# A change to a kernel

A Trainium2 kernel in Tile for eight cores. Each change is traced through the code before it is run; then its result is given, and at the end why.

## The inputs

From the reference program:

~~~python
D_MODEL = 1024
BATCH = 1
SEQ = 1024
DEPTH = 2
CHUNK = 64
N_A = max(1, DEPTH // 2)
N_B = DEPTH - N_A
GDN_HEADS = 8
GDN_HEAD_DIM = 128
GDN_WIDTH = GDN_HEADS * GDN_HEAD_DIM
CONV_WIDTH = 4
SB_HEADS = 16
SB_HEAD_DIM = 64
SB_WIDTH = SB_HEADS * SB_HEAD_DIM
Q_BLOCK = 128
EPS = 1e-6
kernel_name = "yoco_gdn_stickbreaking_trunk"
_drawn_inputs = setup_float32
def setup_float32(seed: int = 0) -> dict:
    key = jax.random.key(0)
    ks = jax.random.split(key, 24)
    D = D_MODEL
    nrm = lambda k, shape, s: jax.random.normal(k, shape, jnp.float32) * s
    dt = jnp.exp(jax.random.uniform(ks[8], (N_A, GDN_HEADS), minval=np.log(1e-3), maxval=np.log(1e-1)))
    return {
        "x": nrm(ks[0], (BATCH, SEQ, D), 1.0),
        "c": nrm(ks[1], (BATCH, D), 1.0),
        "norm_g": 1.0 + nrm(ks[2], (DEPTH, D), 0.02),
        "w_ada": nrm(ks[3], (DEPTH, D, 3 * D), 0.5 * D ** -0.5),
        "b_ada": nrm(ks[4], (DEPTH, 3 * D), 0.02),
        "w_in_a": nrm(ks[5], (N_A, D, 4 * GDN_WIDTH + 2 * GDN_HEADS), D ** -0.5),
        "conv_w_a": nrm(ks[6], (N_A, CONV_WIDTH, 3 * GDN_WIDTH), CONV_WIDTH ** -0.5),
        "a_log_a": jnp.log(jax.random.uniform(ks[7], (N_A, GDN_HEADS), minval=1.0, maxval=16.0)),
        "dt_bias_a": dt + jnp.log(-jnp.expm1(-dt)),
        "o_gain_a": 1.0 + nrm(ks[9], (N_A, GDN_HEAD_DIM), 0.02),
        "w_out_a": nrm(ks[10], (N_A, GDN_WIDTH, D), GDN_WIDTH ** -0.5),
        "kv_norm_g": 1.0 + nrm(ks[11], (D,), 0.02),
        "w_ada_kv": nrm(ks[12], (D, 2 * D), 0.5 * D ** -0.5),
        "b_ada_kv": nrm(ks[13], (2 * D,), 0.02),
        "w_kv": nrm(ks[14], (D, 2 * SB_WIDTH), D ** -0.5),
        "k_gain": 1.0 + nrm(ks[15], (SB_HEAD_DIM,), 0.02),
        "w_in_b": nrm(ks[16], (N_B, D, 2 * SB_WIDTH), D ** -0.5),
        "q_gain_b": 1.0 + nrm(ks[17], (N_B, SB_HEAD_DIM), 0.02),
        "w_out_b": nrm(ks[18], (N_B, SB_WIDTH, D), SB_WIDTH ** -0.5),
    }
def setup_float32(seed=0):
    import zlib
    import numpy as np
    out = dict(_drawn_inputs(seed))
    spreads = {}
    factors = {'norm_g': 7.725,
     'b_ada': 2.929,
     'o_gain_a': 8.0,
     'kv_norm_g': 8.0,
     'b_ada_kv': 8.0,
     'k_gain': 8.0,
     'q_gain_b': 8.0}
    for name, (base, spread) in spreads.items():
        noise = np.random.default_rng([zlib.crc32(name.encode()), seed]).standard_normal(out[name].shape)
        drawn = base * np.exp(spread * noise) if base else spread * noise
        out[name] = __import__('jax').numpy.asarray(drawn.astype(out[name].dtype))
    for name, factor in factors.items():
        out[name] = (out[name] * factor).astype(out[name].dtype)
    return out
def setup_inputs():
    return {k: jnp.asarray(v).astype(jnp.bfloat16) for k, v in setup_float32(0).items()}
~~~

## The kernel

This version passes the check below.

~~~python
from concourse import mybir
import concourse.bass as bass
ACT = mybir.ActivationFunctionType
OP = mybir.AluOpType
AX = mybir.AxisListType
ET_ = mybir.EngineType
BF = mybir.dt.bfloat16
HF = mybir.dt.float16
F32 = mybir.dt.float32
G8 = [list(range(8))]
AXES = ("core_a", "core_b", "hbm")
def input_shard_spec():
    return {
        "w_ada": (None, None, AXES),
        "w_ada_kv": (None, AXES),
        "a_log_a": (None, AXES),
        "dt_bias_a": (None, AXES),
    }
def kernel(tc, ins, outs):
    nc = tc.nc
    with tc.manual_schedule(engines={ET_.PE, ET_.SP}):
        body(tc, nc, ins, outs)
def run_interleaved(main, fill, n=1):
    for _ in main:
        for _ in range(n):
            next(fill, None)
    for _ in fill:
        pass
def body(tc, nc, ins, outs):
    V, S, P, T, Y = nc.vector, nc.scalar, nc.gpsimd, nc.tensor, nc.sync
    out = outs[0]
    pools = {}
    def open_pool(name, **kw):
        cm = tc.sbuf_pool(name=name, **kw)
        pools[name] = cm
        return cm.__enter__()
    def close_pool(name):
        pools.pop(name).__exit__(None, None, None)
    sb = open_pool("sb", bufs=1)
    wk = open_pool("wk", bufs=2)
    pp_cm = tc.psum_pool(name="ps", bufs=8)
    pp = pp_cm.__enter__()
    pa = open_pool("pa", bufs=1)
    def bank(dt=F32, n=None):
        return pp.tile([128, n or (512 if dt == F32 else 1024)], dt, name="b", tag="b")
    def t_(shape, dt, name, tag=None, pool=None, at=None):
        if at is None:
            return (pool or sb).tile(shape, dt, name=name, tag=tag or name)
        return pa.tile(shape, dt, name=name, tag=tag or name, offset=at)
    def flat(ap):
        return ap.rearrange("p a b -> p (a b)")
    def after(ins_, dep, reason):
        tc.add_manual_dep(ins_.ins, dep.ins.name, mybir.DependencyInfo(mybir.DependencyClass.Sync, mybir.DependencyReason.DATA), reason=reason)
    O_X = 0
    O_H = O_X + 16384
    O_W = O_H + 16384
    O_A0 = O_W + 8256
    O_PRE = O_A0 + 6144
    O_ACT = O_PRE + 6336
    O_DG = O_ACT + 6144
    O_ET = O_DG + 3072
    O_M1 = O_ET + 4096
    O_STG = O_M1 + 10240
    O_G0 = O_STG + 6144
    O_TH = O_G0 + 2048
    x = ins["x"]
    def rows(ap):
        return ap.rearrange("(a b) -> a b", b=128)
    start = tc.manual_schedule(engines={ET_.PE, ET_.SP, ET_.Pool, ET_.DVE, ET_.Activation})
    start.__enter__()
    RC = t_([8, 128], BF, "RC", at=O_PRE + 4096)
    Y.dma_start(out=RC[:], in_=rows(ins["c"][0, :]))
    wada_src = ins["w_ada"].rearrange("l (k p) c -> p k l c", p=128)
    wada0 = t_([128, 8, 384], BF, "wada0", at=O_A0)
    Y.dma_start(out=wada0[:], in_=wada_src[:, :, 0, :])
    R0 = t_([32, 128], BF, "R0", at=O_PRE + 4352)
    Y.dma_start(out=R0[0:24, :], in_=rows(ins["b_ada"][0, :]))
    Y.dma_start(out=R0[24:32, :], in_=rows(ins["norm_g"][0, :]))
    pid = Y.partition_id()
    xown = t_([128, 1024], BF, "xown")
    Y.dma_start(out=xown[:], in_=x[0, bass.ds(pid * 128, 128), :])
    xt = [t_([128, 1024], BF, f"x{i}", at=O_X + 2048 * i) for i in range(8)]
    def load_x(i):
        return Y.dma_start(out=xt[i][:], in_=x[0, 128 * i : 128 * i + 128, :])
    for i in range(4):
        load_x(i)
    zer = t_([128, 512], BF, "zer", at=O_PRE + 2048 * 3)
    V.memset(zer[:], 0.0)
    def warm(n, w=512, src=None):
        wb = bank()
        z = zer if src is None else src
        for _ in range(n):
            T.matmul(wb[:, 0:w], lhsT=z[:, 0:128], rhs=z[:, 0:w], start=True, stop=True)
    mod0 = t_([128, 8, 4], F32, "mod0")
    cc0 = tc.collective(replica_groups=G8, shared_outs=[mod0[:]], sems=1)
    cc = cc0.__enter__()
    warm(6)
    idn = t_([128, 128], BF, "idn")
    P.memset(idn[:], 0.0)
    P.affine_select(out=idn[:], in_=idn[:], pattern=[[-1, 128]], compare_op=OP.not_equal, fill=1.0, base=0, channel_multiplier=1)
    idh = t_([128, 128], HF, "idh")
    V.tensor_copy(idh[:], idn[:])
    mhalf = t_([128, 16], F32, "mhalf")
    P.memset(mhalf[:], -0.5)
    ones = t_([128, 128], BF, "ones")
    P.memset(ones[:], 1.0)
    U = t_([128, 128], BF, "U")
    P.affine_select(out=U[:], in_=ones[:], pattern=[[1, 128]], compare_op=OP.is_ge, fill=0.0, base=0, channel_multiplier=-1)
    NU = t_([128, 128], BF, "NU")
    P.tensor_scalar(NU[:], U[:], -1.0, None, OP.mult)
    SU = t_([128, 128], HF, "SU")
    P.affine_select(out=SU[:], in_=ones[:], pattern=[[1, 128]], compare_op=OP.is_ge, fill=0.0, base=-1, channel_multiplier=-1)
    z1 = wk.tile([128, 128], BF, name="dgt", tag="dgt", bufs=4)
    P.memset(z1[:], 0.0)
    mpos = t_([128, 128], BF, "mpos")
    P.affine_select(out=mpos[:], in_=z1[:], pattern=[[1, 128]], compare_op=OP.is_ge, fill=1e30, base=0, channel_multiplier=-1)
    mkeep = t_([128, 128], BF, "mkeep")
    P.affine_select(out=mkeep[:], in_=z1[:], pattern=[[-1, 128]], compare_op=OP.is_ge, fill=-1e9, base=-1, channel_multiplier=1)
    masks = {}
    def make_mask(b_):
        m = wk.tile([128, 64], HF, name="mw", tag="mw")
        n2 = 64 // b_
        P.memset(m[:], 1.0)
        mv = m[:].rearrange("p (g j) -> p g j", j=b_)
        P.affine_select(out=mv, in_=mv, pattern=[[-2 * b_, n2], [0, b_]], compare_op=OP.is_ge, fill=0.0, base=-b_, channel_multiplier=1)
        P.affine_select(out=mv, in_=mv, pattern=[[2 * b_, n2], [0, b_]], compare_op=OP.is_ge, fill=0.0, base=2 * b_ - 1, channel_multiplier=-1)
        m4 = t_([128, 256], HF, f"mm{b_}")
        P.tensor_copy(m4[:].rearrange("p (a b) -> p a b", a=4), m[:].unsqueeze(1).to_broadcast([128, 4, 64]))
        masks[b_] = m4
    rc = bank(BF)
    T.transpose(rc[:, 0:8], RC[:], idn[0:8, 0:8])
    thc = t_([128, 8], F32, "thc")
    S.activation(thc[:], rc[:, 0:8], ACT.Tanh, scale=0.5)
    ca = t_([128, 8], HF, "ca")
    V.scalar_tensor_tensor(ca[:], thc[:], 1.0, rc[:, 0:8], OP.add, OP.mult)
    warm(8)
    mp = bank()
    for j in range(3):
        for k in range(8):
            T.matmul(mp[:, j : j + 1], lhsT=wada0[:, k, 128 * j : 128 * j + 128], rhs=ca[:, k : k + 1], start=(k == 0), stop=(k == 7))
    LV = (1, 2, 4, 8, 16, 32, 64)
    ev = t_([128, 7], F32, "ev")
    for l, b_ in enumerate(LV):
        V.reduce_sum(ev[:, l : l + 1], idn[:].rearrange("p (g h j) -> p g h j", h=2, j=b_)[:, :, 0, :], AX.XY)
    Ys = [t_([128, 4, 128], HF, f"Y{h}") for h in range(2)]
    for h in range(2):
        V.memset(Ys[h][:], 0.0)
    dt32 = t_([128, 2], F32, "dt32")
    xs = [t_([128, 1024], HF, f"xs{i}", at=O_STG + 2048 * i if i < 3 else O_M1 + 2048 * (i - 3)) for i in range(8)]
    def rsqrt_(o, i_, scale):
        n = i_.shape[1]
        P.tensor_scalar(o, i_, scale, 1e-6, OP.mult, OP.add)
        P.tensor_tensor(o, o, mhalf[:, 0:n], OP.pow)
    mod0s = t_([128, 4], F32, "mod0s")
    ssx = t_([128, 3], F32, "ssx")
    jx = [t_([128, 512], BF, f"jx{i}", at=O_PRE + 1024 * i) for i in range(2)]
    S.activation(jx[0][:], xown[:, 0:512], ACT.Square, accum_out=ssx[:, 0:1])
    V.scalar_tensor_tensor(jx[1][:], xown[:, 512:1024], 1.0, xown[:, 512:1024], OP.mult, OP.mult, accum_out=ssx[:, 1:2])
    rs_op = P.tensor_tensor(ssx[:, 2:3], ssx[:, 0:1], ssx[:, 1:2], OP.add)
    rsqrt_(mod0s[:, 3:4], ssx[:, 2:3], 1.0 / 1024)
    V.tensor_scalar(mod0s[:, 0:3], mp[:, 0:3], 0.5, None, OP.mult)
    (r,) = cc.sems
    cc.remote_dma_broadcast_einops(mod0[:], mod0s[:], remote_sem=r, repeat="R p f -> S p R f")
    cc.wait_inc(r, 16, acquire=[mod0[:]])
    cc0.__exit__(None, None, None)
    trig0 = cc.last_trigger
    def behind(d, dep=None):
        after(d, trig0 if dep is None else dep, "behind a send")
    for i in range(4, 8):
        behind(load_x(i), rs_op)
    wz = t_([128, 8, 130], BF, "wz", at=O_W)
    wq3 = [t_([128, 8, 128], BF, f"wq{q}", at=O_W + 2112 + 2048 * q) for q in range(3)]
    wina = ins["w_in_a"][0, :, :].rearrange("(k p) c -> p k c", p=128)
    RCW = t_([12, 128], BF, "RCW")
    cw = ins["conv_w_a"][0, :, :]
    for qi in (1, 0, 2):
        behind(Y.dma_start(out=RCW[4 * qi : 4 * qi + 4, :], in_=cw[:, bass.ds(pid * 128 + 1024 * qi, 128)]))
    dtf = t_([128, 2], BF, "sc2")
    behind(Y.dma_start(out=dtf[:, 0:1], in_=ins["a_log_a"][0:1, 0:1].to_broadcast([128, 1])))
    behind(Y.dma_start(out=dtf[:, 1:2], in_=ins["dt_bias_a"][0:1, 0:1].to_broadcast([128, 1])))
    for j in range(2):
        behind(Y.dma_start(out=wz[:, :, 128 + j : 129 + j], in_=wina[:, :, bass.ds(pid + 4096 + 8 * j, 1)]))
    behind(Y.dma_start(out=wz[:, :, 0:128], in_=wina[:, :, bass.ds(pid * 128 + 3072, 128)]))
    for q in (1, 0, 2):
        behind(Y.dma_start(out=wq3[q][:], in_=wina[:, :, bass.ds(pid * 128 + 1024 * q, 128)]))
    rp0 = bank(BF)
    T.transpose(rp0[:, 0:32], R0[:], idn[0:32, 0:32])
    RT0 = t_([128, 32], F32, "RT0")
    V.tensor_copy(RT0[:], rp0[:, 0:32])
    warm(4)
    rsx = mod0[:, :, 3]
    m0 = t_([128, 24], F32, "m0")
    sc0 = t_([128, 8], F32, "sc0")
    def scale_x(i, eng):
        if eng is S:
            S.activation(xs[i][:], xt[i][:], ACT.Copy, scale=mod0[:, i, 3:4])
            return
        eng.tensor_scalar(xs[i][:], xt[i][:], mod0[:, i, 3:4], None, OP.mult)
    for b_ in LV:
        make_mask(b_)
    scale_x(0, V)
    scale_x(1, S)
    scale_x(2, V)
    V.tensor_tensor(m0[:].rearrange("p (r j) -> p r j", j=3), mod0[:, :, 0:3], RT0[:, 0:24].rearrange("p (r j) -> p r j", j=3), OP.add)
    V.scalar_tensor_tensor(sc0[:], m0[:, 8:16], 1.0, RT0[:, 24:32], OP.add, OP.mult)
    scale_x(4, V)
    scale_x(3, S)
    hT = [[t_([128, 512], HF, f"hT{k}_{hh}", at=O_H + 8192 * hh + 1024 * k) for k in range(8)] for hh in range(2)]
    def trans_x(hh):
        bs = [bank(HF) for _ in range(4)]
        for i in range(4):
            for k in range(8):
                c0 = 512 * (k % 2) + 128 * i
                T.transpose(bs[k // 2][:, c0 : c0 + 128], xs[4 * hh + i][:, 128 * k : 128 * k + 128], idh[:])
            if hh == 0:
                warm(1)
        return bs
    def evac_x(hh, b, g, eng):
        for k in (2 * g, 2 * g + 1):
            src = b[:, 512 * (k % 2) : 512 * (k % 2) + 512]
            if eng is S:
                S.activation(hT[hh][k][:], src, ACT.Identity, scale=sc0[:, k : k + 1], bias=m0[:, k : k + 1])
            else:
                V.tensor_scalar(hT[hh][k][:], src, sc0[:, k : k + 1], m0[:, k : k + 1], OP.mult, OP.add)
    bx0 = trans_x(0)
    evac_x(0, bx0[0], 0, S)
    evac_x(0, bx0[1], 1, S)
    evac_x(0, bx0[2], 2, V)
    scale_x(5, V)
    evac_x(0, bx0[3], 3, V)
    scale_x(6, V)
    scale_x(7, V)
    bx1 = trans_x(1)
    rpc = bank(BF)
    T.transpose(rpc[:, 0:12], RCW[:], idn[0:12, 0:12])
    RTC = t_([128, 12], F32, "RTC")
    V.tensor_copy(RTC[:], rpc[:, 0:12])
    V.tensor_copy(dt32[:], dtf[:])
    ea = t_([128, 1], F32, "ea")
    S.activation(ea[:], dt32[:, 0:1], ACT.Exp)
    evac_x(1, bx1[0], 0, V)
    evac_x(1, bx1[3], 3, S)
    evac_x(1, bx1[1], 1, V)
    evac_x(1, bx1[2], 2, V)
    R = t_([64, 128], BF, "R")
    P.memset(R[:], 0.0)
    behind(Y.dma_start(out=R[0:24, :], in_=rows(ins["b_ada"][1, :])))
    behind(Y.dma_start(out=R[24:40, :], in_=rows(ins["b_ada_kv"])))
    behind(Y.dma_start(out=R[40:48, :], in_=rows(ins["norm_g"][1, :])))
    behind(Y.dma_start(out=R[48:56, :], in_=rows(ins["kv_norm_g"])))
    for j in range(2):
        behind(Y.dma_start(out=R[56:57, 64 * j : 64 * j + 64], in_=ins["k_gain"].rearrange("(o a) -> o a", o=1)))
        behind(Y.dma_start(out=R[57:58, 64 * j : 64 * j + 64], in_=ins["q_gain_b"][0:1, :]))
    behind(Y.dma_start(out=R[58:59, :], in_=ins["o_gain_a"][0:1, :]))
    wada1 = t_([128, 8, 384], BF, "wada1", at=O_M1)
    behind(Y.dma_start(out=wada1[:], in_=wada_src[:, :, 1, :]))
    wadk = t_([128, 8, 256], BF, "wadk", at=O_M1 + 6144)
    behind(Y.dma_start(out=wadk[:], in_=ins["w_ada_kv"].rearrange("(k p) c -> p k c", p=128)))
    dcv = [t_([128, 4, 128], HF, f"dcv{q}", at=O_DG + 1024 * q) for q in range(3)]
    def taps(q):
        for j in range(4):
            P.tensor_scalar(dcv[q][:, j, :], idn[:], RTC[:, 4 * q + j : 4 * q + j + 1], None, OP.mult)
    taps(1)
    gates = [t_([128, 1024], HF, "gate0", at=O_G0), t_([128, 1024], HF, "gate1", at=O_ET)]
    def gate_gen(gi, mm, eng):
        for hh in range(2):
            b = bank()
            for i in range(4):
                k = 4 * hh + i
                dgt = wk.tile([128, 128], HF, name="dgt", tag="dgt", bufs=4)
                eng.tensor_scalar(dgt[:], idn[:], mm[:, 16 + k : 17 + k], None, OP.mult)
                T.matmul(b[:, 128 * i : 128 * i + 128], lhsT=ones[:], rhs=dgt[:], start=True, stop=True)
            S.copy(gates[gi][:, 512 * hh : 512 * hh + 512], b[:])
            yield
    Xs, XTs = [], []
    for h in range(2):
        for nm, l in (("X", Xs), ("XT", XTs)):
            t = t_([128, 4, 128], HF, f"{nm}s{h}", at=O_X + 12288 + 2048 * (nm == "X") + 1024 * h)
            V.tensor_copy(t[:], idh[:].unsqueeze(1).to_broadcast([128, 4, 128]))
            l.append(t)
    pre = [[t_([128, 515], HF, f"pre{qi}_{hh}", at=O_PRE + 1056 * (3 * hh + qi)) for qi in range(3)] for hh in range(2)]
    act = [[t_([128, 512], HF, f"act{qi}_{hh}", at=O_ACT + 1024 * (3 * hh + qi)) for qi in range(3)] for hh in range(2)]
    for q in range(3):
        V.memset(pre[0][q][:, 0:3], 0.0)
    zs = t_([128, 8, 128], HF, "zs", at=O_A0 + 4096)
    zab = t_([128, 8, 2], F32, "zab")
    zbanks = {}
    def th_tile(n=512):
        return wk.tile([128, n], F32, name="th", tag="th")
    def zab_proj(hh):
        for i2 in range(2):
            b = bank()
            for i in range(2):
                c0 = 128 * (2 * i2 + i)
                for k in range(8):
                    T.matmul(b[:, 130 * i : 130 * i + 130], lhsT=hT[hh][k][:, c0 : c0 + 128], rhs=wz[:, k, :], start=(k == 0), stop=(k == 7))
            b3 = b[:, 0:260].rearrange("p (a c) -> p a c", c=130)
            t0 = 4 * hh + 2 * i2
            V.tensor_copy(zab[:, t0 : t0 + 2, :], b3[:, :, 128:130])
            zbanks[t0] = b3
    def zsilu(t0):
        b3 = zbanks.pop(t0)[:, :, 0:128]
        th = th_tile(256)
        t3 = th[:].rearrange("p (a c) -> p a c", a=2)
        S.activation(t3, b3, ACT.Tanh, scale=0.5)
        V.scalar_tensor_tensor(zs[:, t0 : t0 + 2, :], t3, 1.0, b3, OP.add, OP.mult)
    def proj(hh, qi, eng):
        b = bank()
        for k in range(8):
            T.matmul(b[:], lhsT=wq3[qi][:, k, :], rhs=hT[hh][k][:], start=(k == 0), stop=(k == 7))
            if k % 2 == 1:
                yield
        (S.copy if eng is S else V.tensor_copy)(pre[hh][qi][:, 3:515], b[:])
        if hh == 0:
            P.tensor_copy(pre[1][qi][:, 0:3], pre[0][qi][:, 512:515])
    def conv(hh, qi):
        b = bank()
        for j in range(4):
            T.matmul(b[:], lhsT=dcv[qi][:, j, :], rhs=pre[hh][qi][:, j : j + 512], start=(j == 0), stop=(j == 3))
            if j % 2 == 1:
                yield
        th = th_tile()
        S.activation(th[:], b[:], ACT.Tanh, scale=0.5)
        yield
        V.scalar_tensor_tensor(act[hh][qi][:], th[:], 1.0, b[:], OP.add, OP.mult)
    def run(g):
        for _ in g:
            pass
    beta = t_([128, 8], F32, "beta")
    ya = t_([128, 8], F32, "ya")
    zab_proj(0)
    zsilu(0)
    zsilu(2)
    run(proj(0, 1, S))
    gg = gate_gen(0, m0, P)
    zab_proj(1)
    S.activation(ya[:], zab[:, :, 1], ACT.Softplus, bias=dt32[:, 1:2])
    ghi = t_([128, 8], BF, "ghi")
    V.tensor_scalar(ghi[:], ya[:], ea[:, 0:1], None, OP.mult)
    glo = t_([128, 8], BF, "glo")
    V.scalar_tensor_tensor(glo[:], ya[:], ea[:, 0:1], ghi[:], OP.mult, OP.subtract)
    S.activation(beta[:], zab[:, :, 0], ACT.Tanh, scale=0.5)
    P.tensor_scalar(beta[:], beta[:], 0.5, 0.5, OP.mult, OP.add)
    k1 = proj(1, 1, V)
    run(k1)
    k0c = conv(0, 1)
    run(k0c)
    b = bank()
    T.matmul(b[:, 0:8], lhsT=U[:], rhs=ghi[:], start=True, stop=False)
    T.matmul(b[:, 0:8], lhsT=U[:], rhs=glo[:], start=False, stop=True)
    T.matmul(b[:, 8:16], lhsT=ones[:], rhs=ghi[:], start=True, stop=False)
    T.matmul(b[:, 8:16], lhsT=ones[:], rhs=glo[:], start=False, stop=True)
    eg2 = t_([128, 16], F32, "eg2")
    S.activation(eg2[:], b[:, 0:16], ACT.Exp, scale=-1.0)
    eg, egl = eg2[:, 0:8], eg2[:, 8:16]
    gc = t_([128, 8], F32, "gc")
    V.tensor_copy(gc[:], b[:, 0:8])
    kd0 = t_([128, 8], F32, "kd0")
    V.tensor_sub(kd0[:], gc[:], b[:, 8:16])
    S.activation(kd0[:], kd0[:], ACT.Exp)
    ET = [t_([128, 4, 128], HF, f"ET{h}", at=O_ET + 1024 * h) for h in range(2)]
    ETs = [t_([128, 4, 128], HF, f"ETs{h}", at=O_ET + 2048 + 1024 * h) for h in range(2)]
    def decay(h):
        b = bank()
        for i in range(4):
            n = 4 * h + i
            o = b[:, 128 * i : 128 * i + 128]
            hi, lo = ghi[:, n : n + 1].to_broadcast([128, 128]), glo[:, n : n + 1].to_broadcast([128, 128])
            T.matmul(o, lhsT=hi, rhs=U[:], start=True, stop=False)
            T.matmul(o, lhsT=lo, rhs=U[:], start=False, stop=False)
            T.matmul(o, lhsT=NU[:], rhs=hi, start=False, stop=False)
            T.matmul(o, lhsT=NU[:], rhs=lo, start=False, stop=False)
            T.matmul(o, lhsT=idn[:], rhs=mpos[:], start=False, stop=True)
        S.activation(flat(ET[h][:]), b[:], ACT.Exp, scale=-1.0)
        V.tensor_tensor(ETs[h][:], ET[h][:], SU[:].unsqueeze(1).to_broadcast([128, 4, 128]), OP.mult)
    decay(0)
    next(gg, None)
    next(gg, None)
    next(gg, None)
    taps(0)
    taps(2)
    k1c = conv(1, 1)
    run(k1c)
    ss = t_([128, 16], F32, "ss")
    nb2 = t_([128, 8], F32, "nb2")
    rk = t_([128, 8], F32, "rk")
    ik = t_([128, 8], F32, "ik")
    brk = t_([128, 8], F32, "brk")
    nbrk = t_([128, 8], F32, "nbrk")
    kd = t_([128, 8], F32, "kd")
    HT = {}
    for j, nm in enumerate(("NT", "ke", "kdec", "Qd", "attT", "dM")):
        HT[nm] = [t_([128, 4, 128], HF, f"{nm}{h}", at=O_X + 2048 * j + 1024 * h) for h in range(2)]
    HT["vb"] = [t_([128, 4, 128], HF, f"vb{h}", at=O_A0 + 1024 * h) for h in range(2)]
    for j, nm in enumerate(("u", "wn", "MT", "QT", "og")):
        HT[nm] = [t_([128, 4, 128], HF, f"{nm}{h}", at=O_H + 2048 * j + 1024 * h) for h in range(2)]
    Sb = [t_([128, 128], HF, f"Sb{n}", at=O_A0 + 2048 + 256 * n) for n in range(8)]
    ogT = t_([128, 8, 128], HF, "ogT", at=O_PRE)
    so = t_([128, 8], F32, "so")
    e2 = t_([128, 8], F32, "e2")
    fr = t_([128, 8], F32, "fr")
    RT = t_([128, 64], F32, "RT")
    def bc(ap, n=4):
        return ap.unsqueeze(2).to_broadcast([128, n, 128])
    def v4(b):
        return b[:, 0:512].rearrange("p (a b) -> p a b", a=4)
    def sumsq(h, qi, eng):
        a_ = act[h][qi]
        sq = wk.tile([128, 512], HF, name="sq", tag="sq")
        eng.tensor_tensor(sq[:], a_[:], a_[:], OP.mult)
        b = bank(n=8)
        for i in range(4):
            T.matmul(b[:, i : i + 1], lhsT=sq[:, 128 * i : 128 * i + 128], rhs=ones[:, 0:1], start=True, stop=True)
        o = 8 * (qi == 0) + 4 * h
        V.tensor_scalar(ss[:, o : o + 4], b[:, 0:4], 4e-6, None, OP.add)
    def gram(h):
        c4 = slice(4 * h, 4 * h + 4)
        ak = act[h][1]
        b = bank()
        for i in range(4):
            T.matmul(b[:, 128 * i : 128 * i + 128], lhsT=ak[:, 128 * i : 128 * i + 128], rhs=ak[:, 128 * i : 128 * i + 128], start=True, stop=True)
        sumsq(h, 1, V)
        V.reciprocal(nb2[:, c4], ss[:, c4])
        V.scalar_tensor_tensor(nb2[:, c4], nb2[:, c4], -1.0, beta[:, c4], OP.mult, OP.mult)
        for i in range(4):
            V.scalar_tensor_tensor(HT["NT"][h][:, i, :], b[:, 128 * i : 128 * i + 128], nb2[:, 4 * h + i : 4 * h + i + 1], ETs[h][:, i, :], OP.mult, OP.mult)
        P.tensor_tensor(rk[:, c4], ss[:, c4], mhalf[:, 0:4], OP.pow)
        P.tensor_tensor(ik[:, c4], ss[:, c4], rk[:, c4], OP.mult)
        P.tensor_scalar(ik[:, c4], ik[:, c4], 0.5, None, OP.mult)
        P.tensor_tensor(brk[:, c4], beta[:, c4], rk[:, c4], OP.mult)
        P.tensor_scalar(nbrk[:, c4], brk[:, c4], -1.0, None, OP.mult)
        P.tensor_tensor(kd[:, c4], kd0[:, c4], rk[:, c4], OP.mult)
    def trans4(a_):
        b = bank(HF, n=512)
        for i in range(4):
            T.transpose(b[:, 128 * i : 128 * i + 128], a_[:, 128 * i : 128 * i + 128], idh[:])
        return v4(b)
    def scale4(dst, src, sc, h):
        for i in range(4):
            S.activation(dst[:, i, :], src[:, i, :], ACT.Copy, scale=sc[:, 4 * h + i : 4 * h + i + 1])
    def prep_k(h):
        c4 = slice(4 * h, 4 * h + 4)
        bk = trans4(act[h][1])
        yield
        scale4(HT["ke"][h], bk, eg, h)
        V.tensor_tensor(HT["kdec"][h][:], bk, bc(kd[:, c4]), OP.mult)
        for i in range(4):
            P.tensor_scalar(HT["dM"][h][:, i, :], idh[:], egl[:, 4 * h + i : 4 * h + i + 1], None, OP.mult)
        yield
    def prep_v(h):
        c4 = slice(4 * h, 4 * h + 4)
        bv = trans4(act[h][2])
        yield
        V.tensor_tensor(HT["vb"][h][:], bv, bc(ik[:, c4]), OP.mult)
    def prep_q(h):
        c4 = slice(4 * h, 4 * h + 4)
        aq, ak, av = act[h]
        b = bank()
        for i in range(4):
            T.matmul(b[:, 128 * i : 128 * i + 128], lhsT=ak[:, 128 * i : 128 * i + 128], rhs=aq[:, 128 * i : 128 * i + 128], start=True, stop=True)
        yield
        for i in range(4):
            V.scalar_tensor_tensor(HT["attT"][h][:, i, :], b[:, 128 * i : 128 * i + 128], rk[:, 4 * h + i : 4 * h + i + 1], ET[h][:, i, :], OP.mult, OP.mult)
        bq = trans4(aq)
        yield
        scale4(HT["Qd"][h], bq, eg, h)
        yield
        sumsq(h, 0, V)
        V.tensor_scalar(e2[:, c4], ss[:, 8 + 4 * h : 12 + 4 * h], 4.0 * 128 * 1e-6, None, OP.mult)
    def cols(t, lb, par):
        return t.rearrange("p a (g h j) -> p (a g) h j", h=2, j=lb)[:, :, par, :]
    def cols1(t, lb, par):
        return t.rearrange("p (g h j) -> p g h j", h=2, j=lb)[:, :, par, :]
    def solve_level(h, l):
        lb = LV[l]
        NT, X, XT = HT["NT"][h], Xs[h], XTs[h]
        b = bank(n=256)
        for i in range(4):
            T.matmul(b[:, 64 * i : 64 * i + 64], lhsT=NT[:, i, :], rhs=cols1(X[:, i, :], lb, 0), start=True, stop=True)
        Yt = Ys[h]
        V.tensor_tensor(cols(Yt[:], lb, 0), b[:].rearrange("p (g j) -> p g j", j=lb), masks[lb][:].rearrange("p (g j) -> p g j", j=lb), OP.mult)
        yield
        b2 = bank(n=256)
        for i in range(4):
            T.matmul(b2[:, 64 * i : 64 * i + 64], lhsT=Yt[:, i, :], rhs=cols1(XT[:, i, :], lb, 1), start=True, stop=True)
        if lb < 64:
            b3 = bank(n=256)
            for i in range(4):
                o = b3[:, 64 * i : 64 * i + 64]
                T.matmul(o, lhsT=idh[:], rhs=cols1(X[:, i, :], lb, 0), start=True, stop=False)
                T.matmul(o, lhsT=XT[:, i, :], rhs=cols1(Yt[:, i, :], lb, 0), start=False, stop=True)
        xo_ = cols(XT[:], lb, 1)
        V.scalar_tensor_tensor(xo_, b2[:].rearrange("p (g j) -> p g j", j=lb), ev[:, l : l + 1], xo_, OP.mult, OP.add)
        if lb < 64:
            S.copy(cols(X[:], lb, 0), b3[:].rearrange("p (g j) -> p g j", j=lb))
        yield
    def post(h):
        c4 = slice(4 * h, 4 * h + 4)
        XT = XTs[h]
        ke, vb, kdec, Qd, attT, dM = (HT[n][h] for n in ("ke", "vb", "kdec", "Qd", "attT", "dM"))
        u, wn, MT, QT = (HT[n][h] for n in ("u", "wn", "MT", "QT"))
        b = bank()
        for i in range(4):
            T.matmul(b[:, 128 * i : 128 * i + 128], lhsT=XT[:, i, :], rhs=ke[:, i, :], start=True, stop=True)
        V.tensor_tensor(wn[:], v4(b), bc(nbrk[:, c4]), OP.mult)
        b = bank()
        for i in range(4):
            T.matmul(b[:, 128 * i : 128 * i + 128], lhsT=XT[:, i, :], rhs=vb[:, i, :], start=True, stop=True)
        scale4(u, v4(b), brk, h)
        yield
        b = bank()
        for i in range(4):
            o = b[:, 128 * i : 128 * i + 128]
            T.matmul(o, lhsT=idh[:], rhs=dM[:, i, :], start=True, stop=False)
            T.matmul(o, lhsT=wn[:, i, :], rhs=kdec[:, i, :], start=False, stop=True)
        V.tensor_copy(flat(MT[:]), b[:])
        b = bank()
        for i in range(4):
            o = b[:, 128 * i : 128 * i + 128]
            T.matmul(o, lhsT=Qd[:, i, :], rhs=idh[:], start=True, stop=False)
            T.matmul(o, lhsT=wn[:, i, :], rhs=attT[:, i, :], start=False, stop=True)
        S.copy(flat(QT[:]), b[:])
        yield
    obs = {}
    def out_block(n):
        h, i = n // 4, n % 4
        attT, u, QT = (HT[nm][h] for nm in ("attT", "u", "QT"))
        ob = bank(n=128)
        T.matmul(ob[:], lhsT=attT[:, i, :], rhs=u[:, i, :], start=True, stop=(n == 0))
        if n > 0:
            T.matmul(ob[:], lhsT=QT[:, i, :], rhs=Sb[n][:], start=False, stop=True)
        j = wk.tile([128, 128], BF, name="jo", tag="jo")
        S.activation(j[:], ob[:], ACT.Square, scale=(4.0 / 128) ** 0.5, accum_out=so[:, n : n + 1])
        obs[n] = ob
    def out_scale(n):
        c2 = slice(n - 1, n + 1)
        P.tensor_tensor(fr[:, c2], so[:, c2], e2[:, c2], OP.add)
        P.tensor_tensor(fr[:, c2], fr[:, c2], mhalf[:, 0:2], OP.pow)
    def out_gate(n):
        for m in (n - 1, n):
            V.scalar_tensor_tensor(HT["og"][m // 4][:, m % 4, :], obs.pop(m)[:], fr[:, m : m + 1], zs[:, m, :], OP.mult, OP.mult)
    def out_trans(n):
        tb = bank(HF, n=256)
        for j, m in enumerate((n - 1, n)):
            T.transpose(tb[:, 128 * j : 128 * j + 128], HT["og"][m // 4][:, m % 4, :], idh[:])
        S.activation(flat(ogT[:, n - 1 : n + 1, :]), tb[:], ACT.Copy, scale=RT[:, 58:59])
    def scan():
        for n in range(8):
            h, i = n // 4, n % 4
            kdec, u, MT = (HT[nm][h] for nm in ("kdec", "u", "MT"))
            if n < 7:
                b = bank(n=128)
                T.matmul(b[:], lhsT=kdec[:, i, :], rhs=u[:, i, :], start=True, stop=(n == 0))
                if n > 0:
                    T.matmul(b[:], lhsT=MT[:, i, :], rhs=Sb[n][:], start=False, stop=True)
                V.tensor_copy(Sb[n + 1][:], b[:])
            out_block(n)
            if n % 2 == 1:
                out_scale(n)
            if n >= 3 and n % 2 == 1:
                out_gate(n - 2)
            if n >= 4 and n % 2 == 0:
                out_trans(n - 3)
            yield
        out_gate(7)
        out_trans(5)
        out_trans(7)
    def params_T():
        rp1 = bank(BF)
        T.transpose(rp1[:, 0:64], R[:], idn[0:64, 0:64])
        V.tensor_copy(RT[:], rp1[:, 0:64])
        yield
    mp1 = []
    def mod1_gen():
        mp = bank()
        for w, n, o in ((wada1, 3, 0), (wadk, 2, 3)):
            for j in range(n):
                for k in range(8):
                    T.matmul(mp[:, o + j : o + j + 1], lhsT=w[:, k, 128 * j : 128 * j + 128], rhs=ca[:, k : k + 1], start=(k == 0), stop=(k == 7))
                yield
        mod1s = t_([128, 8], F32, "mod1s")
        P.memset(mod1s[:], 0.0)
        V.tensor_scalar(mod1s[:, 0:5], mp[:, 0:5], 0.5, None, OP.mult)
        mod1 = t_([128, 8, 8], F32, "mod1")
        with tc.collective(replica_groups=G8, shared_outs=[mod1[:]], sems=1) as cc:
            (r,) = cc.sems
            cc.remote_dma_broadcast_einops(mod1[:], mod1s[:], remote_sem=r, repeat="R p f -> S p R f")
            cc.wait_inc(r, 16, acquire=[mod1[:]])
        mp1.extend([mod1])
        yield
    def mod1_use():
        mod1 = mp1[0]
        m1 = t_([128, 24], F32, "m1")
        P.tensor_tensor(m1[:].rearrange("p (r j) -> p r j", j=3), mod1[:, :, 0:3], RT[:, 0:24].rearrange("p (r j) -> p r j", j=3), OP.add)
        mk = t_([128, 16], F32, "mk")
        P.tensor_tensor(mk[:].rearrange("p (r j) -> p r j", j=2), mod1[:, :, 3:5], RT[:, 24:40].rearrange("p (r j) -> p r j", j=2), OP.add)
        sc1 = t_([128, 8], F32, "sc1")
        P.tensor_scalar(sc1[:], m1[:, 8:16], 1.0, None, OP.add)
        P.tensor_tensor(sc1[:], sc1[:], RT[:, 40:48], OP.mult)
        sck = t_([128, 8], F32, "sck")
        P.tensor_scalar(sck[:], mk[:, 8:16], 1.0, None, OP.add)
        P.tensor_tensor(sck[:], sck[:], RT[:, 48:56], OP.mult)
        kqg = t_([128, 1], F32, "kqg")
        P.tensor_scalar(kqg[:], RT[:, 56:57], 0.125, None, OP.mult)
        P.tensor_tensor(kqg[:], kqg[:], RT[:, 57:58], OP.mult)
        return m1, mk, sc1, sck, kqg
    woap = t_([128, 8, 1024], HF, "woap")
    wkv = t_([128, 8, 2048], BF, "wkv")
    winb = t_([128, 8, 2048], BF, "winb")
    def bulk_loads():
        big = [(wkv, ins["w_kv"][:, :], j) for j in (0, 1)] + [(winb, ins["w_in_b"][0, :, :], j) for j in (0, 1)]
        big += [(wkv, ins["w_kv"][:, :], j) for j in (2, 3)] + [(winb, ins["w_in_b"][0, :, :], j) for j in (2, 3)]
        for k in range(8):
            wst = t_([128, 1024], BF, f"woa{k}", at=O_STG + 2048 * (k % 3))
            behind(Y.dma_start(out=wst[:], in_=ins["w_out_a"][0, 128 * k : 128 * k + 128, :]))
            (V if k % 3 == 2 else P).tensor_tensor(woap[:, k, :], wst[:], gates[0][:], OP.mult)
            if k >= 2:
                load_big(*big.pop(0))
            yield
        for w in big:
            load_big(*w)
    def load_big(w, src, j):
        for k in range(0, 8, 2):
            behind(Y.dma_start(out=w[:, k : k + 2, 512 * j : 512 * j + 512], in_=src.rearrange("(k p) c -> p k c", p=128)[:, k : k + 2, 512 * j : 512 * j + 512]))
    decay(1)
    gram(0)
    gram(1)
    def solver(h):
        for l in range(7):
            yield from solve_level(h, l)
    def fill_v():
        yield from proj(0, 2, S)
        yield from proj(1, 2, S)
        yield from conv(0, 2)
        yield from conv(1, 2)
        yield from prep_v(0)
        yield from prep_v(1)
        yield from params_T()
        yield from mod1_gen()
    def fill_q():
        yield from prep_k(0)
        yield from proj(0, 0, S)
        yield from prep_k(1)
        yield from proj(1, 0, S)
        yield from conv(0, 0)
        yield from conv(1, 0)
        yield from prep_q(0)
        yield from prep_q(1)
    def z_gen():
        zsilu(4)
        yield
        zsilu(6)
        yield
    def both(*gens):
        gens = list(gens)
        while gens:
            for g_ in list(gens):
                try:
                    next(g_)
                except StopIteration:
                    gens.remove(g_)
                    continue
                yield
    f = both(fill_v(), fill_q(), z_gen())
    sv = [solver(0), solver(1)]
    bl = bulk_loads()
    for st_ in range(14):
        for h in range(2):
            next(sv[h], None)
            next(f, None)
            if st_ % 2 == 1:
                next(f, None)
        if st_ % 2 == 0:
            next(bl, None)
    run(sv[0])
    run(sv[1])
    run(f)
    run(bl)
    run(post(0))
    run(post(1))
    run(scan())
    ogA = t_([128, 8, 128], HF, "ogA", at=O_PRE + 2048)
    def a2a(dst, src):
        with tc.collective(replica_groups=G8, shared_outs=[dst[:]], sems=1) as cc:
            (r,) = cc.sems
            cc.remote_dma_broadcast_einops(dst[:], src[:], remote_sem=r, rearrange="R p S f -> S p R f")
            cc.wait_inc(r, 16, acquire=[dst[:]])
        return cc.last_trigger
    trig1 = a2a(ogA, ogT)
    m1, mk, sc1, sck, kqg = mod1_use()
    run(gate_gen(1, m1, V))
    wobp = t_([128, 8, 1024], HF, "wobp")
    wobs = []
    for k in range(8):
        wst = t_([128, 1024], BF, f"wob{k}", at=O_H + 2048 * k)
        behind(Y.dma_start(out=wst[:], in_=ins["w_out_b"][0, 128 * k : 128 * k + 128, :]), trig1)
        wobs.append(wst)
    warm(4, src=xown)
    x1 = t_([128, 1024], F32, "x1")
    ss1 = t_([128, 2], F32, "ss1")
    yb = []
    for hh in range(2):
        sl = slice(512 * hh, 512 * hh + 512)
        b = bank()
        T.matmul(b[:], lhsT=idn[:], rhs=xown[:, sl], start=True, stop=False)
        for k in range(8):
            T.matmul(b[:], lhsT=ogA[:, k, :], rhs=woap[:, k, sl], start=False, stop=(k == 7))
        j = wk.tile([128, 512], BF, name="j5", tag="th")
        S.activation(j[:], b[:], ACT.Square, accum_out=ss1[:, hh : hh + 1])
        yb.append(b)
    rs1 = t_([128, 1], F32, "rs1")
    V.tensor_add(rs1[:], ss1[:, 0:1], ss1[:, 1:2])
    rsqrt_(rs1[:], rs1[:], 1.0 / 1024)
    xn = t_([128, 1024], HF, "xn", at=O_PRE + 4096)
    V.tensor_scalar(xn[:, 0:512], yb[0][:], rs1[:, 0:1], None, OP.mult)
    S.activation(xn[:, 512:1024], yb[1][:], ACT.Copy, scale=rs1[:, 0:1])
    V.tensor_copy(x1[:, 0:512], yb[0][:])
    S.copy(x1[:, 512:1024], yb[1][:])
    bA, bB = bank(HF), bank(HF)
    for b in (bA, bB):
        for k in range(8):
            T.transpose(b[:, 128 * k : 128 * k + 128], xn[:, 128 * k : 128 * k + 128], idh[:])
    hk = [t_([128, 128], HF, f"hk{k}") for k in range(8)]
    hq = [t_([128, 128], HF, f"hq{k}") for k in range(8)]
    for k in range(8):
        V.tensor_scalar(hk[k][:], bA[:, 128 * k : 128 * k + 128], sck[:, k : k + 1], mk[:, k : k + 1], OP.mult, OP.add)
        S.activation(hq[k][:], bB[:, 128 * k : 128 * k + 128], ACT.Identity, scale=sc1[:, k : k + 1], bias=m1[:, k : k + 1])
    start.__exit__(None, None, None)
    for k in range(8):
        V.tensor_tensor(wobp[:, k, :], wobs[k][:], gates[1][:], OP.mult)
    close_pool("pa")
    pb = open_pool("pb", bufs=1, reuse_waits="tile")
    st = {n: t_([128, 8, 128], HF, n, pool=pb) for n in ("kTs", "qTs", "vs", "zTs", "kTa", "qTa", "va", "zTa", "o2", "oA")}
    kTs, qTs, vs, zTs, kTa, qTa, va, zTa, o2, oA = st.values()
    def proj1(h, w, c0):
        b = bank()
        for k in range(8):
            T.matmul(b[:], lhsT=h[k][:], rhs=w[:, k, c0 : c0 + 512], start=(k == 0), stop=(k == 7))
        return b
    def head_norm(b):
        b3 = b[:].rearrange("p (a d) -> p a d", d=64)
        s2 = pb.tile([128, 8, 64], F32, name="s2", tag="s2", bufs=2)
        S.activation(s2[:], b3, ACT.Square)
        ssh = wk.tile([128, 8], F32, name="ssh", tag="ssh")
        V.reduce_sum(ssh[:], s2[:], AX.X)
        rsh = wk.tile([128, 8], F32, name="rsh", tag="rsh")
        rsqrt_(rsh[:], ssh[:], 1.0 / 64)
        nb = pb.tile([128, 512], HF, name="nb", tag="nb", bufs=4)
        V.tensor_tensor(nb[:].rearrange("p (a d) -> p a d", d=64), b3, rsh[:].unsqueeze(2).to_broadcast([128, 8, 64]), OP.mult)
        return nb
    def to_T(nb, dst, hh, scale):
        tb = bank(HF, n=512)
        for i in range(4):
            T.transpose(tb[:, 128 * i : 128 * i + 128], nb[:, 128 * i : 128 * i + 128], idh[:])
        o = flat(dst[:, 4 * hh : 4 * hh + 4, :])
        if scale is None:
            S.copy(o, tb[:])
        else:
            S.activation(o, tb[:], ACT.Copy, scale=scale)
    nk0 = head_norm(proj1(hk, wkv, 0))
    nk1 = head_norm(proj1(hk, wkv, 512))
    nq0 = head_norm(proj1(hq, winb, 0))
    nq1 = head_norm(proj1(hq, winb, 512))
    to_T(nk0, kTs, 0, kqg[:, 0:1])
    to_T(nk1, kTs, 1, kqg[:, 0:1])
    a2a(kTa, kTs)
    bv0 = proj1(hk, wkv, 1024)
    to_T(nq0, qTs, 0, None)
    bv1 = proj1(hk, wkv, 1536)
    to_T(nq1, qTs, 1, None)
    a2a(qTa, qTs)
    S.copy(flat(vs[:, 0:4, :]), bv0[:])
    V.tensor_copy(flat(vs[:, 4:8, :]), bv1[:])
    a2a(va, vs)
    zz = []
    for hh in range(2):
        b = proj1(hq, winb, 1024 + 512 * hh)
        sg = pb.tile([128, 512], F32, name="sg", tag="sg", bufs=2)
        S.activation(sg[:], b[:], ACT.Sigmoid)
        z_ = pb.tile([128, 512], HF, name="zz", tag="zz", bufs=2)
        V.tensor_tensor(z_[:], b[:], sg[:], OP.mult)
        zz.append(z_)
    for hh in range(2):
        to_T(zz[hh], zTs, hh, None)
    a2a(zTa, zTs)
    kflat = flat(kTa[:])
    def att_logits(i, h):
        n = 128 * (i + 1)
        hp = slice(64 * h, 64 * h + 64)
        keep = pb.tile([128, 1024], F32, name="keep", tag="keep", bufs=3)
        for c0 in range(0, n, 512):
            cw_ = min(512, n - c0)
            b = bank()
            T.matmul(b[:, 0:cw_], lhsT=qTa[hp, i, :], rhs=kflat[hp, c0 : c0 + cw_], start=True, stop=(c0 + cw_ < n))
            if c0 + cw_ == n:
                T.matmul(b[:, cw_ - 128 : cw_], lhsT=idn[:], rhs=mkeep[:], start=False, stop=True)
            S.activation(keep[:, c0 : c0 + cw_], b[:, 0:cw_], ACT.Sigmoid, scale=-1.0)
        A = pb.tile([128, 1040], F32, name="A", tag="A", bufs=3)
        P.memset(A[:, n : n + 1], 1.0)
        kr = keep[:, 0:n][:, ::-1]
        V.tensor_tensor_scan(A[:, 0:n][:, ::-1], kr, kr, 1.0, OP.mult, OP.bypass)
        w = pb.tile([128, 1024], HF, name="w", tag="w", bufs=3)
        P.tensor_tensor(w[:, 0:n], A[:, 1 : n + 1], A[:, 0:n], OP.subtract)
        return w
    def att_trans(i, h, w):
        n = 128 * (i + 1)
        tb = bank(HF)
        for s in range(i + 1):
            T.transpose(tb[:, 128 * s : 128 * s + 128], w[:, 128 * s : 128 * s + 128], idh[:])
        wT = pb.tile([128, 1024], HF, name="wT", tag="wT", bufs=3)
        S.copy(wT[:, 0:n], tb[:, 0:n])
        return wT
    oTs = {}
    def att_out(i, h, wT):
        hp = slice(64 * h, 64 * h + 64)
        if h == 0:
            oTs[i] = bank(n=128)
        oT = oTs[i]
        for s in range(i + 1):
            T.matmul(oT[hp, :], lhsT=va[:, s, hp], rhs=wT[:, 128 * s : 128 * s + 128], start=(s == 0), stop=(s == i))
        if h == 1:
            V.tensor_tensor(o2[:, i, :], oT[:], zTa[:, i, :], OP.mult)
    units = [(i, h) for i in range(7, -1, -1) for h in range(2)]
    ws, wts = {}, {}
    for step in range(len(units) + 4):
        if step < len(units):
            ws[step] = att_logits(*units[step])
        if 0 <= step - 2 < len(units):
            wts[step - 2] = att_trans(*units[step - 2], ws.pop(step - 2))
        if 0 <= step - 3 < len(units):
            att_out(*units[step - 3], wts.pop(step - 3))
    a2a(oA, o2)
    xo = t_([128, 1024], BF, "xo", pool=pb)
    for hh in range(2):
        sl = slice(512 * hh, 512 * hh + 512)
        b = bank()
        for k in range(8):
            T.matmul(b[:], lhsT=oA[:, k, :], rhs=wobp[:, k, sl], start=(k == 0), stop=(k == 7))
        V.tensor_tensor(xo[:, sl], b[:], x1[:, sl], OP.add)
    xall = t_([128, 8, 1024], BF, "xall", tag="wkv")
    with tc.collective(replica_groups=G8, shared_outs=[xall[:]], sems=1) as cc:
        (r,) = cc.sems
        cc.remote_dma_broadcast_einops(xall[:], xo[:], remote_sem=r, repeat="R p f -> S p R f")
        cc.wait_inc(r, 16, acquire=[xall[:]])
    for i in range(8):
        (Y if i % 2 else S).dma_start(out=out[0, 128 * i : 128 * i + 128, :], in_=xall[:, i, :])
    close_pool("pb")
    pp_cm.__exit__(None, None, None)
    close_pool("wk")
    close_pool("sb")
~~~

## The check

Each version is built for the chip and then run in the instruction-level simulator with its race detector on. The run must end, and the outputs must be finite and agree with the reference within bounds. A version can fail by a data race, a semaphore race, a deadlock, NaN or inf, wrong values, a read of memory that it has not written, or a refusal by the build. The simulator fills memory that was never written with NaN and refuses most reads of bytes that still belong to an earlier tile. Tile gives a tile its slot at its first write; tiles of one tag take their slots in the order in which the code first writes them, while other ready work may be reordered; a deadlock over slots is found when the kernel is built.

## Change 1, to the kernel above

~~~diff
--- before.py
+++ after.py
@@ -1,5 +1,7 @@
 from concourse import mybir
 import concourse.bass as bass
+from concourse.libnrt import get_dma_mask_from_physical
+from concourse.replica_groups import PhysicalAddress, logical_to_physical_core_id
 ACT = mybir.ActivationFunctionType
 OP = mybir.AluOpType
 AX = mybir.AxisListType
@@ -20,6 +22,16 @@
     nc = tc.nc
     with tc.manual_schedule(engines={ET_.PE, ET_.SP}):
         body(tc, nc, ins, outs)
+def phys_of(arm, rank):
+    chip = arm.logical - arm.logical % 8
+    return logical_to_physical_core_id(chip + rank, arm.node_id_4, trn_type="TRN2")
+def to_root(arm, rank):
+    return PhysicalAddress.from_phys(phys_of(arm, rank), node_id=arm.node_id_4)
+def engines_of(arm, rank):
+    return get_dma_mask_from_physical(int(arm) % 128, phys_of(arm, rank))
+def arrivals(arm):
+    here = phys_of(arm, 0)
+    return sum(bin(get_dma_mask_from_physical(phys_of(arm, r), here)).count("1") for r in range(8))
 def run_interleaved(main, fill, n=1):
     for _ in main:
         for _ in range(n):
@@ -831,19 +843,29 @@
             att_out(*units[step - 3], wts.pop(step - 3))
     a2a(oA, o2)
     xo = t_([128, 1024], BF, "xo", pool=pb)
+    xall = t_([128, 8, 1024], BF, "xall", tag="wkv")
     for hh in range(2):
         sl = slice(512 * hh, 512 * hh + 512)
         b = bank()
         for k in range(8):
             T.matmul(b[:], lhsT=oA[:, k, :], rhs=wobp[:, k, sl], start=(k == 0), stop=(k == 7))
         V.tensor_tensor(xo[:, sl], b[:], x1[:, sl], OP.add)
-    xall = t_([128, 8, 1024], BF, "xall", tag="wkv")
-    with tc.collective(replica_groups=G8, shared_outs=[xall[:]], sems=1) as cc:
-        (r,) = cc.sems
-        cc.remote_dma_broadcast_einops(xall[:], xo[:], remote_sem=r, repeat="R p f -> S p R f")
-        cc.wait_inc(r, 16, acquire=[xall[:]])
-    for i in range(8):
-        (Y if i % 2 else S).dma_start(out=out[0, 128 * i : 128 * i + 128, :], in_=xall[:, i, :])
+    with tc.collective(replica_groups=G8, shared_outs=[xall[:]], sems=2) as cc:
+        for arm in tc.SwitchCoreId([ET_.Pool], n=512):
+            me = arm.logical % 8
+            root = to_root(arm, 0)
+            for hh in range(2):
+                sl = slice(512 * hh, 512 * hh + 512)
+                cc.remote_dma(xall[:, me, sl], xo[:, sl], remote_sem=cc.sems[hh], pid=root.pnc, routing_id=root.rid, dma_engine_mask=engines_of(arm, 0))
+            if me == 0:
+                for hh in range(2):
+                    cc.wait_inc(cc.sems[hh], arrivals(arm), acquire=[xall[:, :, 512 * hh : 512 * hh + 512]])
+    with tc.If(pid == 0):
+        for hh in range(2):
+            sl = slice(512 * hh, 512 * hh + 512)
+            for i in range(0, 8, 2):
+                rows2 = out[0, 128 * i : 128 * i + 256, sl].rearrange("(a p) c -> p a c", p=128)
+                Y.dma_start(out=rows2, in_=xall[:, i : i + 2, sl])
     close_pool("pb")
     pp_cm.__exit__(None, None, None)
     close_pool("wk")
~~~

### Trace

**Step 1. Hunks in order.**
- Imports add `get_dma_mask_from_physical`, `PhysicalAddress` and `logical_to_physical_core_id`.
- New helpers `phys_of`, `to_root`, `engines_of` and `arrivals` compute core numbers, an address, an engine mask and a wait count at build time.
- `xall = t_([128, 8, 1024], BF, "xall", tag="wkv")` moves above the last projection loop. Shape and tag are unchanged.
- The final broadcast on one semaphore becomes a `SwitchCoreId([ET_.Pool], n=512)`. In each arm two `remote_dma` send halves of `xo` into `xall[:, me, sl]` on rank 0, on `cc.sems[0]` and `cc.sems[1]`. Only the `me == 0` arm waits.
- Eight stores alternating S and Y, on every core, become eight stores on Y inside `tc.If(pid == 0)`. Each takes two row blocks and one column half.

**Step 2. The moved tile.** `wkv` is [128, 8, 2048] bf16, 32768 bytes per partition; `xall` is 16384 bytes in the same single slot of `sb`. Could the earlier `tile()` call take the slot while `wkv` is still read? The last reader is `bv1 = proj1(hk, wkv, 1536)`, written well before the attention units. The slot is taken at the first write, which is the collective, and the loop between writes only `b` and `xo`. The move changes no lifetime.

**Step 3. Remote readiness.** Rank 3 could finish its `xo` while rank 0 is still reading `wkv`. Its remote write would then land on live weights. The collective still names `shared_outs=[xall[:]]`, the same declaration that guards the slot in the earlier form. Also, before rank 3 can form `xo` it must have received `oA`, including rank 0's share. Rank 0's `o2` needs `kTa`, `qTa` and `va`, the last of which is sent from `vs`, filled from `bv0` and `bv1`. Those are the last `wkv` products, so rank 0 has finished reading `wkv` by then. The data chain closes this independently of the handshake.

**Step 4. Semaphore counts.** The old wait was 16 for eight senders, so each sender contributed 2 increments, one per engine used towards that destination. The new count is `sum(bin(get_dma_mask_from_physical(phys_of(arm, r), here)).count("1") for r in range(8))`. For r = 0 this is the mask from rank 0 to itself, for r = 4 from rank 4 to rank 0, for r = 7 from rank 7 to rank 0. The sender uses `get_dma_mask_from_physical(int(arm) % 128, phys_of(arm, rank))` with rank 0. Do the two first arguments agree? `int(arm) % 128` is the physical core within the node if the arm's integer is a physical id, and `phys_of(arm, me)` maps chip plus rank to the same kind of number. The separate field `arm.logical` and `n=512` (4 × 128) fit that reading. With two engines per pair the sum is 16, the old constant. The body of the mask function is not printed.

**Step 5. Can one wait be met by another half?** The Trainium skill's DMA page warns that two DMAs in flight on one semaphore can satisfy a wait before all of the first's data has landed, because engines finish independently. Here half 0 counts only on `cc.sems[0]` and half 1 only on `cc.sems[1]`. Each wait asks for the complete total of all eight senders to its half, so no partial set meets it. On ranks 1 to 7 no DMA targets their two semaphores and no arm waits, so no core there can hang on them.

**Step 6. Addresses of the sends.** For `me = 0`, `hh = 0` the destination is slots 0 to 511 of row block 0; for `me = 4`, `hh = 1`, columns 512 to 1023 of block 4; for `me = 7`, `hh = 1`, the last 1024 bytes of the tile. Source and destination are both [128, 512] bf16 with partitions first, so any engine count dividing 128 splits evenly. The 16 pieces are disjoint and cover `xall` completely.

**Step 7. Order from `xo` to the send.** `V.tensor_tensor(xo[:, sl], ...)` writes each half and the Pool-issued sends read it. Every send names the `xo` slice as its operand, so the dependence is visible to the tracker. `xo` lives in `pb`, which closes afterwards; nothing is opened after it, so no later tile reuses the bytes.

**Step 8. Acquire and store.** In arm 0 the waits acquire `xall[:, :, 0:512]` and `xall[:, :, 512:1024]`. The stores stand after the switch and read `xall[:, i : i + 2, sl]`. They are on SP while the waits sit in a Pool arm. Does an edge exist on rank 0? The acquire counts as an access to the tile before the reads in program order, and the tracker emits a cross-engine wait. On other ranks the stores are not executed.

**Step 9. Store shapes.** For `i = 0` the rows are 0 to 255, for `i = 4` 512 to 767, for `i = 6` 768 to 1023. `"(a p) c -> p a c"` with p = 128 gives [128, 2, 512], matching `xall[:, i : i + 2, sl]`. The Trainium skill's DMA page objects to a non-leading dimension that steps whole partitions on the SBUF side; here partitions are dim 0 of `xall` and the `a` step is on the DRAM side. The eight regions are disjoint and cover 1024 × 1024.

**Step 10. The condition.** `pid = Y.partition_id()` belongs to SP and is reused in many earlier `bass.ds(pid * 128 ...)` expressions. The `If` body holds only Y stores, so only SP needs the value. Whether `==` is a runtime comparison like `rv < n` is not printed; a plain Python comparison would remove or refuse the stores.

**Step 11. Ranks 1 to 7 write no output.** `out` on those cores is never touched, where every core used to write all of it. Is each core's copy compared, or one? No output sharding is printed, and every core formerly wrote the same complete tensor, so rank 0's copy holds the complete result. How the check collects copies is a left-out deciding line.

**Step 12. Weighing.** Counts, addresses, slot lifetime and ordering close. The riskiest new access is rank 0's read of `xall`, closed by `cc.wait_inc(cc.sems[hh], arrivals(arm), acquire=...)` on one semaphore per half. What stays open is the collection of outputs from ranks 1 to 7, whose unwritten copies would appear as NaN, and acceptance of a wait found in one arm only. The printed lines show no fault, so the forecast is a pass.

Verdict before the run: it passes the check (chance of passing: 68 in 100).

### Result

The version passed the check.

## Why change 1 passed

A near version read memory that it had not written, or went out of bounds:

~~~text
concourse.bass_interp.WorkerFailure: Worker process crashed during simulation: 3 (exit code 1), 4 (exit code 1), 5 (exit code 1), 6 (exit code 1), 7 (exit code 1), 8 (exit code 1)
Worker 3 raised RuntimeError: Attempt to read data for sbuf tensor xall_2298 (id: 352) accessed memory that's potentially conflicting with
- wkv_742 (line 60, id: 182)
(The other workers' errors are in this exception's `raised`, and on stderr.)
~~~

From that version to this one:

~~~diff
--- before.py
+++ after.py
@@ -861,8 +861,10 @@
                 for hh in range(2):
                     cc.wait_inc(cc.sems[hh], arrivals(arm), acquire=[xall[:, :, 512 * hh : 512 * hh + 512]])
-    for hh in range(2):
-        sl = slice(512 * hh, 512 * hh + 512)
-        for i in range(8):
-            (Y if i % 2 else S).dma_start(out=out[0, 128 * i : 128 * i + 128, sl], in_=xall[:, i, sl])
+    with tc.If(pid == 0):
+        for hh in range(2):
+            sl = slice(512 * hh, 512 * hh + 512)
+            for i in range(0, 8, 2):
+                rows2 = out[0, 128 * i : 128 * i + 256, sl].rearrange("(a p) c -> p a c", p=128)
+                Y.dma_start(out=rows2, in_=xall[:, i : i + 2, sl])
     close_pool("pb")
     pp_cm.__exit__(None, None, None)
~~~

The easiest break was the read of `xall` on ranks 1 to 7. Every send goes to `root = to_root(arm, 0)`, so no bytes of `xall` arrive on those ranks. There the slot of `tag="wkv"` still holds the weights.

No semaphore can guard that read. By the tools' settled rule, `cc.wait_inc` as called here only declares a count, and later readers of the acquired buffer wait for it. A reader after the join waits for the largest count over the arms, and the join pads the arms that announced none. Only the `me == 0` arm announces, so a store on rank 3 would be released with nothing received.

`with tc.If(pid == 0):` therefore keeps the kernel right: only the rank that received data runs the stores. There, the wait on `cc.sems[hh]` for `arrivals(arm)` covers all eight senders to that half.

The near version ran the stores on every core. Worker 3 reported a read of `xall_2298` conflicting with `wkv_742`, which is the old tile under the same tag. The message pins this pair. Its differing lines also regroup the stores by two row blocks and move them all to Y, but neither change supplies missing data.

On a chip. No chip run of this version is shown, and a pass in the simulator leaves that open.

The trace in hindsight. The forecast was right. Step 8 decided it with "On other ranks the stores are not executed", but gave no reason why that is essential. Step 12 named "rank 0's read of `xall`" as the riskiest access; the near run shows it was the read on the other ranks. Step 8's "the waits sit in a Pool arm" is false: the declaration executes nothing on Pool, and the later stores carry the wait. Step 1's "Only the `me == 0` arm waits" has the same fault, since that arm only announces. Step 5's reason that "no arm waits, so no core there can hang on them" is false too: counts are waited for by later readers and at the end of the kernel, and ranks 1 to 7 do not hang because the join pads the arms that announced nothing. Step 4's sum of 16 rested on an unprinted mask function and step 3 partly on the unprinted handshake, though its data chain holds. The pass settles the doubts of steps 10, 11 and 12 for this check: the `If` builds, outputs unwritten on ranks 1 to 7 do not fail it, and a one-arm wait is accepted.

To carry over. When a broadcast to all cores becomes a gather to one, check that every later read of the gathered buffer runs only on the receiving core; a wait announced in that core's arm does not supply data on the others.
